# A change to a kernel

A Trainium2 kernel in Tile. Each change is traced through the code before it is run; then its result is given, and at the end why.

## The inputs

From the reference program:

~~~python
D_MODEL = 2048
BATCH = 1
SEQ = 128
DEPTH = 2
DEC_BATCH = 1
DEC_SEQ = 128
PAST_LEN = 128
GRID_W = 64
A_WIDTH = 1024
A_HEADS = 8
A_DK = A_WIDTH // A_HEADS
A_DV = A_WIDTH // A_HEADS
B_WIDTH = 1024
B_GROUPS = 4
B_CHUNK = 128
C_GROUPS = 4
SCAN_CHUNK = 64
D_FF = 5632
CONV_W = 3
N_HGRN_LAYERS = (DEPTH + 1) // 2
IN_WIDTH_0 = 5 * A_WIDTH + 2 * B_WIDTH
IN_SPLITS = (A_WIDTH, 2 * A_WIDTH, 3 * A_WIDTH, 4 * A_WIDTH, 5 * A_WIDTH, 5 * A_WIDTH + B_WIDTH)
EPS = 1e-6
kernel_name = 'hybrid_hgrn2_gmlp_fnet_convffn_diffusion_step'
_first_inputs = setup_inputs
_narrow_inputs = setup_inputs
~~~

The reference program's inputs, by name, type and shape:

~~~text
x_prompt: float32 [1, 128, 2048]
x_sample: float32 [1, 128, 2048]
state_l0_hgrn: float32 [1, 2, 8, 128, 128]
c: float32 [1, 2048]
c_ctx: float32 [2048]
mod_w_0: float32 [2048, 12288]
mod_b_0: float32 [12288]
norm1_0: float32 [2048]
w_in_0: float32 [2048, 7168]
hgrn_lb: float32 [2, 2, 1024]
hgrn_gnorm_0: float32 [128]
gmlp_vnorm_0: float32 [1024]
gmlp_ws_0: float32 [4, 128, 128]
gmlp_bs_0: float32 [4, 128]
w_out_0: float32 [2048, 2048]
norm2_0: float32 [2048]
ffn_up_0: float32 [2048, 11264]
ffn_conv_w_0: float32 [3, 11264]
ffn_conv_b_0: float32 [11264]
ffn_down_0: float32 [5632, 2048]
mod_w_1: float32 [2048, 12288]
mod_b_1: float32 [12288]
norm1_1: float32 [2048]
w_out_1: float32 [2048, 2048]
norm2_1: float32 [2048]
ffn_up_1: float32 [2048, 11264]
ffn_conv_w_1: float32 [3, 11264]
ffn_conv_b_1: float32 [11264]
ffn_down_1: float32 [5632, 2048]
final_norm: float32 [2048]
~~~

## The kernel

This version passes the check below. Parts that the changes do not touch are left out, as marked.

~~~python
from collections import deque
from contextlib import ExitStack
import numpy as np
import concourse.bass as bass
import concourse.tile as tile
from concourse import mybir
from concourse._compat import with_exitstack
F32 = mybir.dt.float32
F32R = mybir.dt.float32r
U8 = mybir.dt.uint8
BF16 = mybir.dt.bfloat16
AF = mybir.ActivationFunctionType
ALU = mybir.AluOpType
PSUM = bass.MemoryType.PSUM
P = 128
D = 2048
KD = D // P
T = 256
HEADS = 8
# ... lines 20 to 25 left out
ROWS_POOL = "rows"
# ... lines 27 to 31 left out
HL_BUFS = 3
# ... lines 33 to 37 left out
BOTH = ("raw", "pieces")
SQ_DVE = 3
P_SUM = lambda nc: nc.gpsimd
SPARE = 2
THROUGH = 1
# ... lines 43 to 51 left out
DVE_MODS = {20, 24, 26, 28, 29, 32, 35, 36, 38, 44, 47}
MISC_BUFS = 3
C_N1, C_N2, C_FIN = (0, 32), (16, 48), 64
# ... lines 55 to 61 left out
class Stream:
    def __init__(self, tc, raw_pool, hl_pool):
        self.tc, self.nc, self.hl_pool = tc, tc.nc, hl_pool
        self.last_split = None
        self.pools = {"raw": raw_pool}
        self.bufs = {"raw": RAW_BUFS, "early": EARLY_BUFS, "rows": 1, "quarter": 1}
        self.steps = []
        self.units = []
# ... lines 70 to 75 left out
    def unit(self, ap, steps, pool="raw"):
        u = dict(ap=ap, left=len(steps), tile=None, pool=pool)
        if self.first and steps[0]["kind"] == "main":
            self.first -= 1
            self.units.insert(self.place, u)
            self.place += 1
        else:
            self.units.append(u)
        for s in steps:
            s["u"] = u
            self.steps.append(s)
    def mark(self):
        self.place = len(self.units)
    def to_mark(self, n):
        self.first = n
    def call(self, fn):
        self.steps.append(dict(kind="call", fn=fn))
    def run(self):
        nc = self.nc
        todo = [s for s in self.steps if s["kind"] == "main"]
        state = dict(split=0, dma=0)
        order = {p: [u for u in self.units if u["pool"] == p] for p in self.bufs}
        for of_pool in order.values():
            for i, u in enumerate(of_pool):
                u["n"] = i
        def loads():
            while state["dma"] < len(self.units):
                u = self.units[state["dma"]]
                pool = u["pool"]
                before = u["n"] - self.bufs[pool]
                if before >= 0 and order[pool][before]["left"]:
                    break
                if pool not in self.pools:
                    break
                width = 1024 if pool == "quarter" else 2048
                u["tile"] = self.pools[pool].tile([P, width], F32, tag=pool, name=pool, bufs=self.bufs[pool])
                nc.sync.dma_start(out=u["tile"][:, : u["ap"].shape[-1]], in_=u["ap"])
                state["dma"] += 1
        def used(s):
            s["u"]["left"] -= 1
            loads()
        def split_next():
            s = todo[state["split"]]
# ... lines 119 to 124 stand in the diff
            nc.scalar.copy(out=wh, in_=r)
            self.last_split = nc.vector.tensor_tensor(out=wl, in0=r, in1=wh.bitcast(F32), op=ALU.subtract).ins
            s["w"] = (wh, wl)
            state["split"] += 1
            used(s)
            return True
        def loaded(s):
            loads()
            while s["u"]["tile"] is None:
                self.next_slow() if self.slow else self.soon.popleft()()
        done = 0
        loads()
        for s in self.steps:
            if s["kind"] == "call":
                s["fn"]()
            elif s["kind"] == "ahead":
                while state["split"] < done + s["n"] and split_next():
                    pass
            elif s["kind"] == "raw":
                loaded(s)
                s["fn"](s["u"]["tile"])
                used(s)
            elif s["kind"] == "pieces":
                loaded(s)
                pieces, end = s["fn"](s["u"]["tile"])
                self.slow.extend(pieces[:-1])
                self.slow.append(lambda f=pieces[-1], s=s: (f(), used(s)))
                if end:
                    self.slow.append(end)
            else:
                while state["split"] < min(len(todo), done + HL_BUFS) and split_next():
# ... lines 156 to 159 left out
                if s["pre"]:
                    s["pre"]()
                s["fn"](*s.pop("w"))
                done += 1
                for _ in range(1 + (len(self.soon) > 3)):
# ... lines 165 to 169 left out
    def next_slow(self):
        with self.tc.issue_after(self.last_split):
# ... lines 172 to 175 left out
    def need(self, flag):
        while flag not in self.flags and (self.slow or self.soon):
            self.next_slow() if self.slow else self.soon.popleft()()
    def some(self):
        for q in (self.tails, self.bg):
            while q:
                f = q.popleft()
                if f is None:
                    break
                f()
    def flush(self):
        while self.bg or self.tails:
            self.some()
        self.hurry()
# ... lines 190 to 196 left out
    def flag(self, name, queue=None):
        (self.bg if queue is None else queue).append(lambda: self.flags.add(name))
@with_exitstack
def backbone_kernel(ctx: ExitStack, tc: tile.TileContext, a: dict):
    nc = tc.nc
    const = ctx.enter_context(tc.tile_pool(name="const", bufs=1))
    raw_pool = ctx.enter_context(tc.tile_pool(name="raw", bufs=RAW_BUFS))
    hl_pool = ctx.enter_context(tc.tile_pool(name="hl", bufs=HL_BUFS))
    tmp = ctx.enter_context(tc.tile_pool(name="tmp", bufs=2))
    acc_pool = ctx.enter_context(tc.tile_pool(name="acc", bufs=ACC_BUFS, space=PSUM))
    misc_pool = ctx.enter_context(tc.tile_pool(name="misc", bufs=MISC_BUFS, space=PSUM))
    mod_pool = ctx.enter_context(tc.tile_pool(name="modacc", bufs=1, space=PSUM))
# ... lines 209 to 211 left out
    def misc():
        return misc_pool.tile([P, 512], F32, tag="misc", name="misc")
    def acc():
        return acc_pool.tile([P, 512], F32, tag="acc", name="acc")
    X = const.tile([P, KD, T], F32, name="X")
    HS = const.tile([P, KD, 516], F32R, name="HS")
    H = HS[:, :, 2:514]
    held = {}
    late = {}
    cst = const.tile([P, N_CST], F32, name="cst")
    mods = const.tile([P, 12, 2, KD], F32, name="mods")
    amul = const.tile([P, 2, KD], F32, name="amul")
    cs = const.tile([P, KD, 35], F32, name="cs")
    ident = const.tile([P, P], F32, name="ident")
# ... lines 226 to 229 left out
    st = Stream(tc, raw_pool, hl_pool)
    def open_g0():
        held["G0"] = const.tile([P, 16, 512], F32R, tag="g0", name="G0")
    def g0(i):
# ... lines 234 to 236 left out
    def setup():
# ... lines 238 to 247 left out
        top = early.tile([P, 2, HEADS], F32, tag="lbtop", name="top", bufs=1)
# ... lines 249 to 284 left out
        t = mx["zeros"] = pool.tile([P, P], F32R, tag="zeros", name="zeros")
# ... lines 286 to 291 left out
        nc.scalar.copy(out=ms[:, : n * P], in_=ps[:, : n * P])
# ... lines 293 to 299 left out
    def mod_first(kt0, n):
        ps = []
        width = n * P
        per = 2048 // width
# ... lines 304 to 313 left out
        def unit(s, u):
            def fn(raw):
                if s == 0 and u == 0:
                    ps.append(mod_bank())
                for k in range(per):
                    j = k % 4
                    nc.tensor.matmul(
                        ps[0][32 * j : 32 * j + 32, :width],
                        lhsT=cs[:, per * u + k, 3 - s : 35 - s],
                        rhs=raw[:, width * k : width * (k + 1)],
                        start=(s == 0 and u == 0 and k < 4),
                        stop=(s == 1 and u == steps - 1 and k >= per - 4),
                    )
                if s == 1 and u == steps - 1:
                    mod_close(ps[0], n, 8, store)
            return fn
# ... lines 330 to 333 left out
    def mod_section(s):
        ps = []
# ... lines 336 to 338 left out
        left = [4]
        half = []
# ... lines 341 to 361 left out
        def products(cg, u):
            def fn(raw):
                if not ps:
                    ps.append(mod_bank())
                first, last = cg == on_pe[0] and u == 0, cg == on_pe[-1] and u == 3
                for j in range(4):
                    nc.tensor.matmul(
                        ps[0][32 * j : 32 * j + 32, :],
                        lhsT=cs[:, 4 * u + j, 3 - cg : 35 - cg],
                        rhs=raw[:, 512 * j : 512 * j + 512],
                        start=first,
                        stop=last,
                    )
                if last:
                    mod_close(ps[0], 4, 8, store)
            return fn
        def sums(cg, u):
            def row(raw, g, h):
                if not half:
                    half.append(tmp.tile([P, 2, KD], F32, tag="half", name="half"))
# ... lines 382 to 396 left out
            def fn(raw):
                return [lambda h=h: two(raw, h) for h in range(2)], done if u == 3 else None
            return fn
        def quarters(cg, q, pair):
# ... lines 401 to 415 left out
            def end():
                c = slice(4 * cg, 4 * cg + 4)
                nc.vector.tensor_reduce(
                    out=mods[:, s, :, c],
                    in_=part["part"][:, :, :, c].rearrange("p q g k -> p g k q"),
                    op=ALU.add,
                    axis=mybir.AxisListType.X,
                )
                done()
            def fn(raw):
                return [lambda i=i: piece(raw, i) for i in range(2)], end if (q, pair) == (3, 1) else None
            return fn
        part = {}
        for cg in early_dve:
# ... lines 430 to 436 left out
        for _, array, (cg, u) in order:
            kind, f = ("raw", products) if array else ("pieces", sums)
            yield s, a["mod"][16 * (s - 2) + 4 * cg + u], dict(kind=kind, fn=f(cg, u))
    def cond_rows():
        rows = late["rows"] = late["pool"].tile([P, 2, D], F32, tag="wide", name="rows", bufs=1)
# ... lines 442 to 446 left out
    def quarter_rows(q):
        st.finish_slow()
        rows = mx["rows"] = held["mixers"].tile([P, 2, 512], F32, tag="rows", name="rows")
# ... lines 450 to 466 left out
    def put_mod(kind):
        if mod_todo[kind]:
            _, ap, step = mod_todo[kind].popleft()
            st.unit(ap, [step], pool="raw" if kind == "raw" else ROWS_POOL)
    def put_mods_through(s):
        for kind, todo in mod_todo.items():
            while todo and todo[0][0] <= s:
                put_mod(kind)
# ... lines 475 to 477 left out
    def share_mods(kinds):
        early_due[0] += EARLY_RATE
        while early_due[0] >= 1.0:
            early_due[0] -= 1.0
            put_early()
        for kind in kinds:
            mod_due[kind] += mod_rate[kind]
            while mod_due[kind] >= 1.0:
                mod_due[kind] -= 1.0
                put_mod(kind)
    stat = {}
    def add_square(t):
        if t == 0:
            stat["late"] = []
        if t >= 12:
            sq = late["pool"].tile([P, T], F32, tag="sq4", name="sq4", bufs=4)
            nc.scalar.activation(out=sq, in_=X[:, t], func=AF.Square)
            stat["late"].append(sq)
            return
        sq = tmp.tile([P, T], F32, tag="sq", name="sq")
        nc.gpsimd.tensor_tensor(out=sq, in0=X[:, t], in1=X[:, t], op=ALU.mult)
        if t == 0:
            nc.gpsimd.tensor_copy(out=ssum, in_=sq)
        else:
            nc.gpsimd.tensor_tensor(out=ssum, in0=ssum, in1=sq, op=ALU.add)
# ... lines 503 to 527 left out
    def sum_tokens(x, first, last):
        if first:
            stat["ps"] = misc()
        for g in range(2):
            nc.tensor.matmul(
# ... lines 533 to 537 left out
                skip_group_check=True,
            )
    def statistics():
        parts = [ssum] + stat["late"]
        for i, x in enumerate(parts):
            sum_tokens(x, i == 0, i == len(parts) - 1)
    def norm_rows():
        d = spread(rsqrt_mean(stat["ps"][:, 0:2], D, 2))
        def rows():
# ... lines 547 to 559 left out
    def put_norm(gain, sec=None, ahead=HL_BUFS):
        rows = []
# ... lines 562 to 570 left out
        st.steps.append(dict(kind="ahead", n=ahead))
        for _ in range(FILL[0]):
            put_mod("raw")
        st.call(sums)
        for _ in range(FILL[1]):
            put_mod("raw")
        st.call(lambda: rows[0]())
        for _ in range(FILL[2]):
# ... lines 579 to 582 left out
        nc.scalar.copy(out=out[:, 0], in_=src)
        nc.vector.tensor_tensor(out=out[:, 1], in0=src, in1=out[:, 0].bitcast(F32), op=ALU.subtract)
    def split(out, src):
        n = src.shape[-1]
        nc.scalar.copy(out=out[:, 0:n], in_=src)
# ... lines 588 to 592 left out
        (nc.vector if kt in SCALE_DVE else nc.gpsimd).tensor_tensor(
            out=h, in0=X[:, kt], in1=rstd, op=ALU.mult
        )
# ... lines 596 to 614 left out
    def make_u(kt):
        u = tmp.tile([P, T], F32, tag="h", name="u", bufs=H_BUFS)
        for g in range(2):
            s = slice(g * P, (g + 1) * P)
            nc.vector.tensor_scalar(
                out=u[:, s], in0=X[:, kt, s], scalar1=amul[:, g, kt : kt + 1], scalar2=None, op0=ALU.mult
            )
        split(H[:, kt], u)
    def begin_u(gain, sec):
        st.need(("mods", sec - 1))
        st.need(("mods", sec))
        set_amul(gain, sec)
        shift = mods[:, sec - 1].rearrange("p g k -> p k g")
        nc.scalar.copy(out=HS[:, :, 0:2], in_=shift)
        nc.vector.tensor_tensor(
            out=HS[:, :, 514:516], in0=shift, in1=HS[:, :, 0:2].bitcast(F32), op=ALU.subtract
        )
        for kt in range(0, 12, U_STEP):
            for k in range(kt, kt + U_STEP):
                st.bg.append(lambda k=k: make_u(k))
            st.bg.append(None)
    def pre_u(shift, made):
        rows = []
        def pre(kts):
# ... lines 639 to 647 left out
    def pre_h(shift, upto=KD, made=None):
        made = [] if made is None else made
        def pre(kts):
# ... lines 651 to 655 left out
    def t_products(ps, wh, wl, rhs, kts, first, last):
        for j in range(4):
            b, jj = divmod(j, 2)
            c = slice(j * P, (j + 1) * P)
            for i, kt in enumerate(kts):
                for n, (w, xs) in enumerate(((wh, HI), (wh, LO), (wl, HI))):
                    nc.tensor.matmul(
# ... lines 663 to 667 left out
                        skip_group_check=True,
                    )
    def u_products(ps, wh, wl, rhs, kts, first, last):
        for j in range(4):
            c = slice(j * P, (j + 1) * P)
            for kt in kts:
                w2 = wh[:, kt % 2, c], wl[:, kt % 2, c]
                for n, (w, x0, o0) in enumerate(((w2[0], 0, 0), (w2[0], 258, 2), (w2[1], 0, 0))):
                    nc.tensor.matmul(
# ... lines 677 to 681 left out
                        skip_group_check=True,
# ... lines 683 to 695 left out
    def put_unit(ap, kt0, first, last, products, rhs, ps, end, pre=None, banks=2):
        steps = []
        for half in range(ap.shape[-1] // 1024):
            kts = (kt0 + 2 * half, kt0 + 2 * half + 1)
            def fn(wh, wl, kts=kts):
                if kts[0] == first:
                    ps.clear()
                    ps.extend(acc() for _ in range(banks))
                products(ps, wh, wl, rhs, kts, first, last)
                if kts[1] == last:
                    end(ps)
# ... lines 707 to 710 left out
    def put_group(weight, index, nk, products, rhs, end, pre=None, after=None, banks=2, share=BOTH, through=None):
        ps = []
# ... lines 713 to 721 left out
    def put_mixers():
        cur = {}
        class sp:
            @staticmethod
            def tile(*args, **kw):
                return held["mixers"].tile(*args, **{"bufs": 1, **kw})
        def begin():
            st.hurry()
            early.close()
            held["mixers"] = st.pools["quarter"] = phase.enter_context(tc.tile_pool(name="mixers", bufs=1))
# ... lines 732 to 737 left out
        def store(out, ps, spill, func, queue=st.bg, front=False):
# ... lines 739 to 744 left out
            if spill is not None and func is not None:
                todo = (lambda: nc.scalar.activation(out=out, in_=out, func=func), None)
# ... lines 747 to 750 left out
        def end_z(pair):
            def end(ps, spill=None):
                if pair >= 2:
                    st.until(("head", 2 * (pair - 2) + 1))
                Z, K = zk[:, pair % 2, 0], zk[:, pair % 2, 1]
                store(Z.rearrange("p d h t -> p (d h t)"), ps, spill, AF.Sigmoid)
                def gate():
                    for d in range(2):
                        for hh in range(2):
                            h = 2 * pair + hh
                            nc.vector.tensor_scalar(
                                out=Z[:, d, hh],
                                in0=Z[:, d, hh],
                                scalar1=lb[:, 1, d, h : h + 1],
                                scalar2=lb[:, 0, d, h : h + 1],
                                op0=ALU.mult,
                                op1=ALU.add,
                            )
                def key():
                    nc.gpsimd.tensor_scalar(
                        out=K, in0=Z, scalar1=-1.0, scalar2=1.0, op0=ALU.mult, op1=ALU.add
                    )
                    nc.scalar.activation(out=Z, in_=Z, func=AF.Ln)
                st.bg.extend((gate, key, None))
                if pair % 2:
                    queue_pair(pair)
            return end
        def end_t(name, block, func):
            def end(ps, spill=None):
                if block:
                    st.until(("uses", name))
                t = cur[name] = sp.tile([P, 4, T], F32, tag=name, name=name)
                cur[name + " block"] = block
                store(t.rearrange("p j t -> p (j t)"), ps, spill, func, st.bg if name == "q" else st.tails, name == "ga")
            return end
        def end_v(block):
            def end(ps, spill=None):
                if block:
                    st.until(("uses", "v"))
                v = cur["v"] = sp.tile([P, 2, 512], F32, tag="v", name="v")
                store(v.rearrange("p g n -> p (g n)"), ps, spill, None)
                queue_pair(2 * block)
# ... lines 793 to 800 left out
        def queue_head(pair, hh, pt):
# ... lines 802 to 829 left out
            def diffs():
                Dt, E = alloc("D", [P, 2, T]), alloc("E", [P, 2, T])
                for d in range(2):
                    b = chunks(t["B"][:, d])
                    ref, end = (31, 32)[d], (63, 0)[d]
# ... lines 835 to 852 left out
                nc.gpsimd.tensor_tensor(out=t["D"], in0=K, in1=t["D"], op=ALU.mult)
# ... lines 854 to 862 left out
            def scores():
                ps, kt = misc(), misc()
                nc.tensor.matmul(ps[:, :], lhsT=mx["zeros"], rhs=H[:, 0], start=True, stop=True)
                for g in range(2):
                    for d in range(2):
                        s = slice(g * P, (g + 1) * P)
                        nc.tensor.transpose(kt[:, part(g, d)], t["E"][:, d, s], ident)
                        for ch in range(2):
                            o0 = 64 * ch
                            e, l = (0, 32) if d == 0 else (32, 0)
                            for j0, jn, i0 in ((0, 64, l), (e, 32, e)):
                                j0, i0 = o0 + j0, o0 + i0
                                nc.tensor.matmul(
# ... lines 876 to 880 left out
                                    skip_group_check=True,
# ... lines 882 to 888 left out
            def states():
# ... lines 890 to 901 left out
                for d in range(2):
                    end = (63, 0)[d]
# ... lines 904 to 923 left out
            def outputs():
                o = misc()
                for g in range(2):
# ... lines 927 to 933 left out
                    for i, (r, lhsT, rhs) in enumerate(seq):
                        nc.tensor.matmul(
# ... lines 936 to 940 left out
                            skip_group_check=True,
# ... lines 942 to 969 left out
                    nc.tensor.transpose(pt["ps"][:, i * P : (i + 1) * P], pt[("oh", i // 2)][:, c], ident)
# ... lines 971 to 986 left out
        def end_vb(block):
            def end(ps, spill=None):
# ... lines 989 to 1007 left out
                def mix(i):
# ... lines 1009 to 1021 left out
                    for ct in range(2):
# ... lines 1023 to 1034 left out
                        nc.gpsimd.tensor_tensor(out=y, in0=y, in1=u4[:, j], op=ALU.mult)
                        split(g0(SLOT_B[b8]), y)
                for f, i in ((stats, 0), (stats, 1), (mix, 0), (mix, 1)):
                    st.tails.extend((lambda f=f, i=i: f(i), None))
                st.flag(("uses", "u"), st.tails)
            return end
# ... lines 1041 to 1048 left out
        spill = const.tile([P, N_SPILL, 2, 512], F32, tag="g0", name="spill")
        pss = [[] for _ in range(N_SPILL)]
        def to_spill(i, first):
            def end(ps):
                for b in range(2):
                    if first:
                        nc.scalar.copy(out=spill[:, i, b], in_=ps[b])
                    else:
                        nc.vector.tensor_tensor(
                            out=spill[:, i, b], in0=ps[b], in1=spill[:, i, b], op=ALU.add
                        )
            return end
        kt0 = 0
        for s, n in enumerate(CHUNKS):
# ... lines 1063 to 1065 left out
            if final:
                st.call(begin)
            for i in range(N_SPILL):
                products, end = order[i]
                done = (
                    (lambda ps, i=i, end=end: end(ps, spill[:, i])) if final else to_spill(i, s == 0)
# ... lines 1072 to 1075 left out
                put_unit(ap, kt0, kt0, kt0 + n - 1, products, hk, pss[i], done)
                for m in range(n_mods):
                    if m * (N_SPILL - SPARE) // n_mods == i:
                        st.unit(*waiting.popleft(), pool="early")
                        if not waiting:
                            st.call(lambda k=kt0 + n, m=CHUNKS[s + 1]: st.soon.extend(stage_h(k, m)))
                if final:
                    share_mods(BOTH)
            if not final:
                st.call(st.hurry)
            kt0 += n
        st.call(open_g0)
        for i in range(N_SPILL, len(order)):
            products, end = order[i]
            put_group(a["w_in"], 4 * i, KD, products, hk, end)
# ... lines 1091 to 1093 left out
    def put_projection(weight, nk, rhs, sec, square, base=0, after=None, then=None):
        for cg in range(4):
            if then and cg == 3:
                put_mods_through(then[1])
                st.call(lambda: begin_u(*then))
            def end(ps, cg=cg):
                st.need(("mods", sec))
                for j in range(4):
                    t = 4 * cg + j
                    for g in range(2):
                        s = slice(g * P, (g + 1) * P)
                        z = ps[j // 2][:, (j % 2) * T + g * P : (j % 2) * T + (g + 1) * P]
                        nc.vector.scalar_tensor_tensor(
                            out=X[:, t, s],
                            in0=z,
                            scalar=mods[:, sec, g, t : t + 1],
                            in1=X[:, t, s],
                            op0=ALU.mult,
                            op1=ALU.add,
                        )
                    if square:
                        add_square(t)
                if then and cg == 3:
                    st.flush()
                    for t in range(12, KD):
                        make_u(t)
            put_group(
                weight,
                base + cg * (nk // 4),
                nk,
                t_products,
                rhs,
                end,
                None,
                after if cg == 0 else None,
                through=sec if cg == 0 else None,
                share=BOTH if cg < (SQ_DVE if square else 4) else ("raw",),
            )
    def open_late():
        late["pool"] = st.pools["rows"] = ctx.enter_context(tc.tile_pool(name="late", bufs=2))
        late["cw"] = late["pool"].tile([P, 2 * 88 * 4], F32, name="cw", bufs=1)
        nc.sync.dma_start(out=late["cw"], in_=a["cw"])
        late["pos"] = late["pool"].tile([P, 3, P], F32, name="pos", bufs=1)
        nc.sync.dma_start(out=late["pos"], in_=a["pos"])
        cond_rows()
        late["zs"] = deque()
        for i in range(3):
            z = late["pool"].tile([P, 2, 260], F32, name=f"z{i}", bufs=1)
            nc.gpsimd.memset(z, 0.0)
            late["zs"].append(z)
    def put_ffn(layer):
        cw0 = layer * 88 * 4
        def tap(c):
            return late["cw"][:, c : c + 1]
        def conv(z, ft):
            c = late["pool"].tile([P, 260], F32, tag="c", name="c", bufs=C_BUFS)
            w = cw0 + 4 * ft
            o = c[:, 0:258]
            nc.scalar.activation(
                out=o, in_=z[:, 1:259], func=AF.Identity, scale=tap(w + 1), bias=tap(w + 3)
            )
            for i in (0, 2):
                nc.vector.scalar_tensor_tensor(
                    out=o, in0=z[:, i : i + 258], scalar=tap(w + i), in1=o, op0=ALU.mult, op1=ALU.add
                )
            return c
        def rows_of(x, first):
            return x[:, first : first + 130].rearrange("p (r t) -> p r t", t=65)[:, :, 0:64]
        def scaled(z, ps):
            y = late["pool"].tile([P, 516], F32, tag="gate", name="uy")[:, 0:T]
            sh = tmp.tile([P, 2], F32, tag="ush", name="ush")
            nc.vector.tensor_tensor(out=y, in0=ps[:, 2:258], in1=rstd, op=ALU.mult)
            for g in range(2):
                nc.vector.tensor_reduce(
                    out=sh[:, g : g + 1], in_=ps[:, g : g + 259 : 258], op=ALU.add, axis=mybir.AxisListType.X
                )
            for g, out, n in ((0, z[:, 1:129], 1), (1, rows_of(z, 130), 2)):
                y3 = y[:, g * P : (g + 1) * P] if n == 1 else y[:, P:T].rearrange("p (r t) -> p r t", r=2)
                if g in EVAC_DVE:
                    nc.vector.tensor_scalar(
                        out=out, in0=y3, scalar1=sh[:, g : g + 1], scalar2=None, op0=ALU.add
# ... lines 1175 to 1182 left out
        made = []
        pres = pre_u(6 * layer + 3, made), pre_h(6 * layer + 3, made=made)
        for part, nt in enumerate(CUTS):
            for gi in range(nt // 2):
                def end(ps, gi=gi, tile0=tile0):
                    st.flush()
                    zs, cv = [], {}
                    for b in range(2):
                        z = late["zs"][0]
                        late["zs"].rotate(-1)
                        zs += [z[:, 0], z[:, 1]]
                        if len(ps) == 4:
                            for j in range(2):
                                scaled(z[:, j], ps[2 * b + j])
                            continue
                        y = ps[b].rearrange("p (j t) -> p j t", j=2)
                        nc.scalar.copy(out=z[:, :, 1:129], in_=y[:, :, 0:P])
                        for j in range(2):
                            nc.scalar.copy(
                                out=rows_of(z[:, j], 130), in_=y[:, j, P:T].rearrange("p (r t) -> p r t", r=2)
                            )
                    def task(j):
                        cv[j] = conv(zs[j], tile0 + 2 * gi + j % 2 + (NFT if j >= 2 else 0))
                    def gate(j):
                        both = late["pool"].tile([P, 516], F32, tag="gate", name="gate")
                        sg, y = both[:, 0:260], both[:, 260:516]
                        nc.scalar.activation(out=sg[:, 0:258], in_=cv[j][:, 0:258], func=AF.Silu)
                        nc.gpsimd.tensor_tensor(
                            out=y[:, 0:P], in0=sg[:, 0:P], in1=cv[j + 2][:, 0:P], op=ALU.mult
                        )
                        nc.gpsimd.tensor_tensor(
                            out=y[:, P:T].rearrange("p (r t) -> p r t", r=2),
                            in0=rows_of(sg, 129),
                            in1=rows_of(cv[j + 2], 129),
                            op=ALU.mult,
                        )
                        split(g0(2 * gi + j), y)
                    for f, j in ((task, 0), (task, 2), (gate, 0), (task, 1), (task, 3), (gate, 1)):
                        st.bg.extend((lambda f=f, j=j: f(j), None))
                n = tile0 // 2 + gi
                put_group(
                    a["up"][layer],
                    base_up,
                    KD,
                    u_products if n == 0 else t_products,
                    hk,
                    end,
                    pres[n] if n < 2 else None,
                    banks=4 if n == 0 else 2,
                    share=BOTH if n >= SHARE_FROM else (),
                )
                base_up += 4
            put_projection(a["down"][layer], nt, g0, 6 * layer + 5, part == 2, base_down)
            base_down += nt
            tile0 += nt
    def put_fourier():
        d = []
        def dft(raw):
            d.append(late["pool"].tile([P, 2, 4, 256], F32R, tag="wide", name="dft", bufs=1))
            split_pair(d[0], raw[:, 0:1024].rearrange("p (k n) -> p k n", k=4))
        st.call(st.finish_slow)
        st.unit(a["dft"], [dict(kind="raw", fn=dft)])
        def stage1(n):
            cg, g = divmod(n, 2)
            ps = acc()
            hi, lo = slice(g * P, (g + 1) * P), slice(T + g * P, T + (g + 1) * P)
            for k in range(4):
                for m, (xs, w) in enumerate(((hi, 0), (lo, 0), (hi, 1))):
                    nc.tensor.matmul(
                        ps[:, T * (k // 2) : T * (k // 2) + T],
                        lhsT=H[:, 4 * cg + k, xs],
                        rhs=d[0][:, w, k],
                        start=(k == 0 and m == 0),
                        stop=(k == 3 and m == 2),
# ... lines 1257 to 1304 stand in the diff
        def step(n):
            if n < 8:
                made.append(stage1(n))
# ... lines 1308 to 1320 stand in the diff
                nc.vector.scalar_tensor_tensor(
                    out=X[:, kt], in0=X[:, kt], scalar=vec(C_FIN + kt), in1=rstd, op0=ALU.mult, op1=ALU.mult
                )
            else:
                nc.scalar.mul(X[:, kt], X[:, kt], vec(C_FIN + kt))
                nc.gpsimd.tensor_tensor(out=X[:, kt], in0=X[:, kt], in1=rstd, op=ALU.mult)
            if kt % 2 == 1:
                eng = nc.sync if kt % 4 == 1 else nc.scalar
                eng.dma_start(out=a["out_y"][:, kt - 1 : kt + 1], in_=X[:, kt - 1 : kt + 1])
    early = ExitStack()
    st.pools["early"] = early.enter_context(tc.tile_pool(name="early", bufs=EARLY_BUFS))
    setup()
    for n, (ap, steps) in enumerate(mod_first(0, CHUNKS[0])):
        st.unit(ap, steps, pool=("raw", "early")[n % 2])
    st.call(lambda: (st.soon.extend(stage_h(0, CHUNKS[0])), st.hurry()))
    mod_rate.update(raw=RATES[0][0], pieces=RATES[0][1])
    put_mixers()
    early_through()
    def reload_x():
        st.finish_slow()
        st.flush()
        phase.close()
# ... lines 1343 to 1356 stand in the diff
    st.call(finish)
    st.run()
def _host(inputs):
    x = {k: np.asarray(v) for k, v in inputs.items()}
    def per_channel(v):
        return v.reshape(-1, P).T
    def units(w, order):
        k, n = w.shape[0], len(order)
        w = w[:, order].reshape(k // 512, 4, P, n // 512, 512)
        return np.ascontiguousarray(w.transpose(3, 0, 2, 1, 4)).reshape(-1, P, 2048)
    a = {}
    cst = []
    for l in range(2):
        cst += [per_channel(x[f"norm1_{l}"]), per_channel(x[f"norm2_{l}"])]
    cst.append(per_channel(x["final_norm"]))
    cst += [per_channel(x[f"mod_b_{l}"]) for l in range(2)]
    cw = []
    for l in range(2):
        taps = np.concatenate([x[f"ffn_conv_w_{l}"], x[f"ffn_conv_b_{l}"][None]], 0)
        cw.append(taps.reshape(4, 2 * NFT, P).transpose(2, 1, 0).reshape(P, -1))
    a["cw"] = np.concatenate(cw, 1)
    cst.append(x["hgrn_lb"].reshape(2, 2, HEADS, P).transpose(3, 0, 1, 2).reshape(P, 32))
    cst.append(x["hgrn_gnorm_0"].reshape(P, 1))
    cst.append(per_channel(x["gmlp_vnorm_0"]))
    a["cond"] = np.stack([per_channel(x["c_ctx"]), per_channel(x["c"][0])], 1)
    a["crow"] = np.concatenate([x["c_ctx"], x["c"][0]])[None]
    a["cst"] = np.concatenate(cst, 1)
    assert a["cst"].shape == (P, N_CST)
    a["x"] = np.concatenate(
        [x[n][0].reshape(P, KD, P).transpose(2, 1, 0) for n in ("x_prompt", "x_sample")], 2
# ... lines 1387 to 1390 left out
    plain = np.arange(D)
    mod = []
    for l in range(2):
        w = x[f"mod_w_{l}"]
        for i in range(6):
            for cg in range(4):
                v = w[:, D * i + 512 * cg : D * i + 512 * cg + 512]
                rows = 4 * (6 * l + i) + cg in DVE_MODS
                mod.append(v.T.reshape(4, P, D) if rows else units(v, np.arange(512)))
    a["mod"] = np.concatenate(mod[8:], 0)
    w = np.stack([x["mod_w_0"][:, 512 * i : 512 * i + 512] for i in EARLY_DVE])
    a["modq"] = w.reshape(-1, 4, 512, 2, 2, P).transpose(1, 0, 3, 5, 4, 2).reshape(4, -1, P, 1024)
    mod, c0 = [], 0
    for n in CHUNKS:
        for i in range(2):
            w = x["mod_w_0"][:, D * i + c0 : D * i + c0 + n * P].reshape(-1, 16 // n, P, n * P)
            mod.append(w.transpose(0, 2, 1, 3).reshape(-1, P, 2048))
        c0 += n * P
    a["mod0"] = np.concatenate(mod, 0)
    head = np.arange(P)
    def cols(base, tiles):
        return np.concatenate([base + P * t + head for t in tiles])
    A = 1024
    order = []
    for b in range(2):
        blk = range(4 * b, 4 * b + 4)
        def z(pair):
            hs = (2 * pair, 2 * pair + 1)
            return np.concatenate([cols(A, hs), cols(2 * A, hs)])
        order += [z(2 * b), cols(0, blk), cols(3 * A, blk)]
        rest = [z(2 * b + 1), cols(4 * A, blk)]
        order += rest if b == 0 else rest[::-1]
        order += [cols(5 * A, blk), cols(6 * A, blk)]
    a["w_in"] = units(x["w_in_0"], np.concatenate(order))
    rows = np.empty(D, np.int64)
# ... lines 1426 to 1437 stand in the diff
        for i in range(NFT // 2):
            order += [cols(0, (2 * i, 2 * i + 1)), cols(FF, (2 * i, 2 * i + 1))]
        ups.append(units(x[f"ffn_up_{l}"], np.concatenate(order)))
        w = x[f"ffn_down_{l}"]
        cuts = np.cumsum(CUTS[:-1]) * P
        downs.append(np.concatenate([units(v, plain) for v in np.split(w, cuts)]))
    a["up"], a["down"] = np.stack(ups), np.stack(downs)
    a["ident"] = np.eye(P, dtype=np.float32)
    j, i = np.arange(P)[:, None], np.arange(P)[None, :]
    same = (j // 64) == (i // 64)
    fwd, bwd = same & (j <= i), same & (j >= i)
    a["cmask"] = np.concatenate([fwd, bwd, fwd, bwd], 1).astype(np.float32)
    ang = 2 * np.pi * ((j * i) % P) / P
    a["pos"] = (np.stack([np.cos(ang), -np.sin(ang), np.sin(ang)], 1) / 256).astype(np.float32)
    ang = 2 * np.pi * (np.outer(np.arange(256), np.arange(257)) % 512) / 512
    even = [np.cos(ang[:, 0:257:2]), np.sin(ang[:, 2:256:2])]
    odd = [np.cos(ang[:, 1:256:2]), np.sin(ang[:, 1:256:2])]
    dft = np.stack([np.concatenate(x, 1) for x in (even, odd)]).astype(np.float32)
    a["dft"] = dft.reshape(4, P, 256).transpose(1, 0, 2).reshape(P, 1024)
    return {k: np.ascontiguousarray(v) for k, v in a.items()}
_OUTS = {"out_y": (P, KD, T), "out_s": (HEADS, P, 2, P)}
def kernel(**inputs):
# ... lines 1460 to 1463 left out
    for name, v in _host(inputs).items():
        arrays[f"in_{name}"] = v
        a[name] = nc.dram_tensor(
            f"in_{name}", v.shape, mybir.dt.from_np(v.dtype), kind="ExternalInput"
        ).ap()
    for name, shape in _OUTS.items():
        a[name] = nc.dram_tensor(name, shape, F32, kind="ExternalOutput").ap()
# ... lines 1471 to 1474 left out
    y = np.asarray(y).transpose(2, 1, 0).reshape(2, 1, P, D)
    s = np.asarray(s).transpose(2, 0, 1, 3)[None]
    return np.ascontiguousarray(y[0]), np.ascontiguousarray(y[1]), np.ascontiguousarray(s)
~~~

## The check

Each version is built for the chip and then run in the instruction-level simulator with its race detector on. The run must end, and the outputs must be finite and agree with the reference within bounds. A version can fail by a data race, a semaphore race, a deadlock, NaN or inf, wrong values, a read of memory that it has not written, or a refusal by the build. The simulator fills memory that was never written with NaN and refuses most reads of bytes that still belong to an earlier tile. Tile gives a tile its slot at its first write; tiles of one tag take their slots in the order in which the code first writes them, while other ready work may be reordered; a deadlock over slots is found when the kernel is built.

## Change 1, to the kernel above

~~~diff
--- before.py
+++ after.py
@@ -119,6 +119,15 @@
             raw = s["u"]["tile"]
             if raw is None:
                 return False
+            if s["half"] is None:
+                r = raw.rearrange("p (m k n) -> p m k n", m=2, k=2)
+                both = [self.hl_pool.tile([P, 2, 512], F32, tag=t, name=f"{t}m") for t in ("wh", "wl")]
+                for out, op in zip(both, (ALU.add, ALU.subtract)):
+                    self.last_split = nc.vector.tensor_tensor(out=out, in0=r[:, 0], in1=r[:, 1], op=op).ins
+                s["w"] = tuple(both)
+                state["split"] += 1
+                used(s)
+                return True
             wh = self.hl_pool.tile([P, 2, 512], F32R, tag="wh", name="wh")
             wl = self.hl_pool.tile([P, 2, 512], F32R, tag="wl", name="wl")
             r = raw[:, s["half"] * 1024 : (s["half"] + 1) * 1024].rearrange("p (k n) -> p k n", k=2)
@@ -1257,48 +1266,51 @@
                         skip_group_check=True,
                     )
             ab = late["pool"].tile([P, 516], F32, tag="gate", name="ab")
-            a3 = late["pool"].tile([P, P], F32, tag="a3", name="a3")
             nc.scalar.copy(out=ab[:, 0:128], in_=ps[:, 0:128])
             nc.gpsimd.memset(ab[:, 128:129], 0.0)
             nc.scalar.copy(out=ab[:, 129:512], in_=ps[:, 129:512])
-            nc.vector.tensor_copy(out=a3[:, 0:1], in_=ps[:, 128:129])
-            nc.vector.tensor_copy(out=a3[:, 1:P], in_=ps[:, 1:P])
-            return ab, a3
-        def stage2(n, ab, a3):
+            nc.vector.tensor_copy(out=late["top"][:, g, cg : cg + 1], in_=ps[:, 128:129])
+            return ab
+        def stage2(n, ab):
             cg, g = divmod(n, 2)
             y = misc()
-            for i, parts in enumerate(
-                (
-                    ((ab[:, 0:128], 0), (ab[:, 128:256], 1)),
-                    ((a3, 0), (ab[:, 128:256], 2)),
-                    ((ab[:, 256:384], 0),),
-                    ((ab[:, 384:512], 1),),
+            for i, (w, p0, p1) in enumerate(((0, 0, 65), (1, 1, 64))):
+                for par in range(2):
+                    o = 130 * i + (p1 - p0) * par
+                    nc.tensor.matmul(
+                        y[:, o : o + p1 - p0],
+                        lhsT=ab[:, T * par + P * i : T * par + P * i + P],
+                        rhs=late["pos"][:, w, p0:p1],
+                        start=True,
+                        stop=True,
+                    )
+            kt = slice(2 * cg, 2 * cg + 2)
+            nc.scalar.copy(
+                out=late["even"][:, kt, 65 * g : 65 * g + 65], in_=y[:, 0:130].rearrange("p (k n) -> p k n", k=2)
+            )
+            nc.vector.tensor_copy(
+                out=late["odd"][:, kt, 63 * g : 63 * g + 63], in_=y[:, 130:256].rearrange("p (k n) -> p k n", k=2)
+            )
+        def stage2_top():
+            y = misc()
+            for g in range(2):
+                nc.tensor.matmul(
+                    y[:, 65 * g : 65 * g + 65],
+                    lhsT=late["top"][:, g],
+                    rhs=late["pos"][:, 0, 0:65],
+                    start=True,
+                    stop=True,
                 )
-            ):
-                for j, (l, w) in enumerate(parts):
-                    nc.tensor.matmul(
-                        y[:, i * P : (i + 1) * P],
-                        lhsT=l,
-                        rhs=late["pos"][:, w],
-                        start=(j == 0),
-                        stop=(j == len(parts) - 1),
-                    )
-            s = slice(g * P, (g + 1) * P)
-            odd = late["pool"].tile([P, 2, P], F32, tag="odd", name="odd")
-            nc.scalar.copy(out=odd[:, 1], in_=y[:, 3 * P : 4 * P])
-            nc.vector.tensor_tensor(out=odd[:, 0], in0=y[:, 2 * P : 3 * P], in1=odd[:, 1], op=ALU.add)
-            nc.vector.tensor_tensor(out=odd[:, 1], in0=y[:, 2 * P : 3 * P], in1=odd[:, 1], op=ALU.subtract)
-            for i, yv in ((0, y[:, 0:T].rearrange("p (i n) -> p i n", i=2)), (2, odd)):
-                out = held["G0"][:, 4 * cg + i : 4 * cg + i + 2]
-                nc.scalar.copy(out=out[:, :, s], in_=yv)
-                nc.vector.tensor_tensor(
-                    out=out[:, :, T + g * P : T + (g + 1) * P],
-                    in0=yv,
-                    in1=out[:, :, s].bitcast(F32),
-                    op=ALU.subtract,
-                )
+            nc.scalar.copy(out=late["even"][:, 8], in_=y[:, 0:130])
         def begin():
             st.flush()
+            room = const.tile([P, 16 * 512], F32, tag="g0", name="fnet")
+            late["even"] = room[:, 0 : 9 * 130].rearrange("p (k n) -> p k n", k=9)
+            late["odd"] = room[:, 1280 : 1280 + 8 * 126].rearrange("p (k n) -> p k n", k=8)
+            late["top"] = room[:, 2560 : 2560 + T].rearrange("p (g n) -> p g n", g=2)
+            late["wtop"] = room[:, 3072 : 3072 + D]
+            nc.gpsimd.memset(room[:, 2560 : 3072 + D], 0.0)
+            nc.scalar.dma_start(out=late["wtop"][0:4], in_=a["w_top"])
             for kt in range(2):
                 make_folded(kt, 6)
         made = []
@@ -1308,13 +1320,85 @@
             if n < 6:
                 make_folded(4 * (n // 2 + 1) + n % 2, 6)
             if n:
-                stage2(n - 1, *made.pop(0))
+                stage2(n - 1, made.pop(0))
+            if n == 8:
+                stage2_top()
         st.call(begin)
         for n in range(9):
             st.call(lambda n=n: step(n))
             for _ in range(FNET_MODS[n]):
                 put_mod("raw")
         st.call(cond_rows)
+    def put_fourier_out():
+        def products(ps, ws, wd, kts, cg):
+            for j in range(4):
+                b, jj = divmod(j, 2)
+                c = slice(j * P, (j + 1) * P)
+                todo = [(m, T * jj + 130 * m, w[:, i, c], x[:, kt])
+                        for i, kt in enumerate(kts)
+                        for m, (w, x) in enumerate(((ws, late["even"]), (wd, late["odd"])))]
+                if kts[0] == 0:
+                    top = late["wtop"][:, 512 * cg + j * P : 512 * cg + (j + 1) * P]
+                    todo.insert(0, (0, T * jj, top, late["even"][:, 8]))
+                for n, (m, o, w, x) in enumerate(todo):
+                    nc.tensor.matmul(
+                        ps[b][:, o : o + (130, 126)[m]],
+                        lhsT=w,
+                        rhs=x,
+                        start=(kts[0] == 0 and n == 0 and jj == 0),
+                        stop=(kts[0] == 6 and n == len(todo) - 1 and jj == 1),
+                        skip_group_check=True,
+                    )
+        def end(ps, cg):
+            st.need(("mods", 8))
+            for b in range(2):
+                v = ps[b].rearrange("p (j n) -> p j n", j=2)
+                even = v[:, :, 0:130].rearrange("p j (g n) -> p j g n", g=2)
+                odd = v[:, :, 130:256].rearrange("p j (g n) -> p j g n", g=2)
+                oc = late["pool"].tile([P, 2, 2, 63], F32, tag="oc", name="oc")
+                y = late["pool"].tile([P, 516], F32, tag="gate", name="fy")[:, 0:512].rearrange(
+                    "p (j g n) -> p j g n", j=2, g=2
+                )
+                nc.scalar.copy(out=oc, in_=odd)
+                nc.scalar.copy(out=y[:, :, :, 0:128:64], in_=even[:, :, :, 0:65:64])
+                nc.vector.tensor_tensor(out=y[:, :, :, 1:64], in0=even[:, :, :, 1:64], in1=oc, op=ALU.add)
+                nc.vector.tensor_tensor(
+                    out=y[:, :, :, 127:64:-1], in0=even[:, :, :, 1:64], in1=oc, op=ALU.subtract
+                )
+                for j in range(2):
+                    t = 4 * cg + 2 * b + j
+                    for g in range(2):
+                        s = slice(g * P, (g + 1) * P)
+                        nc.vector.scalar_tensor_tensor(
+                            out=X[:, t, s],
+                            in0=y[:, j, g],
+                            scalar=mods[:, 8, g, t : t + 1],
+                            in1=X[:, t, s],
+                            op0=ALU.mult,
+                            op1=ALU.add,
+                        )
+                    add_square(t)
+            if cg == 3:
+                st.flush()
+                for t in range(12, KD):
+                    make_u(t)
+        for cg in range(4):
+            if cg == 3:
+                put_mods_through(10)
+                st.call(lambda: begin_u(C_N2[1], 10))
+            ps = []
+            for u in range(4):
+                def fn(ws, wd, ps=ps, u=u, cg=cg):
+                    if u == 0:
+                        ps.clear()
+                        ps.extend(acc() for _ in range(2))
+                    products(ps, ws, wd, (2 * u, 2 * u + 1), cg)
+                    if u == 3:
+                        end(ps, cg)
+                st.unit(a["w_out1"][4 * cg + u], [dict(kind="main", half=None, fn=fn, pre=None)])
+                share_mods(BOTH if cg < SQ_DVE else ("raw",))
+                if cg == 0 and u == 4 - THROUGH:
+                    put_mods_through(8)
     def finish():
         for kt in range(KD):
             if kt % 3 < 2:
@@ -1343,14 +1427,15 @@
         open_late()
         nc.scalar.dma_start(out=X, in_=a["x"])
     mod_rate.update(raw=RATES[1][0], pieces=RATES[1][1])
-    put_projection(a["w_out"][0], KD, g0, 2, True, after=reload_x, then=(C_N2[0], 4))
+    put_projection(a["w_out"], KD, g0, 2, True, after=reload_x, then=(C_N2[0], 4))
     mod_rate.update(raw=RATES[2][0], pieces=RATES[2][1])
     put_ffn(0)
     put_mods_through(7)
     put_norm(C_N1[1], 7)
     put_fourier()
     mod_rate.update(raw=RATES[3][0], pieces=RATES[3][1])
-    put_projection(a["w_out"][1], KD, g0, 8, True, then=(C_N2[1], 10))
+    put_fourier_out()
+    st.call(open_g0)
     mod_rate.update(raw=RATES[4][0], pieces=RATES[4][1])
     put_ffn(1)
     put_norm(None, ahead=0)
@@ -1426,12 +1511,13 @@
     for t in range(8):
         rows[SLOT_A[t] * P : (SLOT_A[t] + 1) * P] = P * t + head
         rows[SLOT_B[t] * P : (SLOT_B[t] + 1) * P] = A + P * t + head
-    p = np.arange(P)
-    m = np.concatenate([2 * p, np.where(p == 0, 256, 512 - 2 * p), 2 * p + 1, 511 - 2 * p])
-    rows1 = np.concatenate([512 * cg + m for cg in range(4)])
-    a["w_out"] = np.stack(
-        [units(x["w_out_0"][rows], plain), units(x["w_out_1"][rows1], plain)]
-    )
+    a["w_out"] = units(x["w_out_0"][rows], plain)
+    w = x["w_out_1"].reshape(4, 512, D)
+    mirror = np.concatenate([np.zeros((4, 1, D), np.float32), w[:, 510:256:-2]], 1)
+    w1 = np.stack([np.stack([w[:, 0:256:2], w[:, 1:256:2]], 1), np.stack([mirror, w[:, 511:256:-2]], 1)], 1)
+    w1 = w1.reshape(4, 2, 2, P, 4, 512).transpose(4, 0, 3, 1, 2, 5)
+    a["w_out1"] = w1.reshape(16, P, 2048)
+    a["w_top"] = w[:, 256]
     ups, downs = [], []
     for l in range(2):
         order = []
~~~

### Trace

1. Hunks in order.
- `split_next`: a branch for `half is None` makes F32 tiles under hl tags "wh"/"wl", as the sum and difference of the two raw halves.
- Fourier `stage1`: drops `a3` and writes column 128 to `late["top"]`.
- `stage2`: four matmuls into a misc bank, evacuated to `late["even"]`/`late["odd"]`; `stage2_top` is new; `begin` opens `room` under tag "g0".
- `put_fourier_out`: 16 units, accumulation in two acc banks per cg, and an `end` that rebuilds 128 positions from 65 + 63.
- Driver: `w_out` is unstacked and `open_g0` is called before `put_ffn(1)`. Host: `w_out1` and `w_top`.

2. Split branch. `raw` is [P,2048], viewed as m=2, k=2, n=512. `r[:, 0]` is columns 0..1023 and `r[:, 1]` is 1024..2047. ALU.add goes to wh and ALU.subtract to wl, each 1024 fp32, the same 4 KiB as the F32R tiles of the tag. Both inputs are SBUF at partition 0. `left` is 1 for a one-step unit, so `used(s)` frees the raw slot after both reads are traced. The main branch then does `s["fn"](*s.pop("w"))`, and `fn(ws, wd, ps=..., u=..., cg=...)` takes two positionals. `pre` is None and is tested. One wh and one wl per step against HL_BUFS = 3 is the old rhythm.

3. Host layout against that view. `mirror` is one zero row plus `w[:, 510:256:-2]`, that is 510..258, 127 rows, total 128. The odd mirror, 511..257, has 128. The stack is (4, m, parity, 128, D); the reshape and `transpose(4, 0, 3, 1, 2, 5)` give (out cg, frequency cg, p, m, parity, n). Unit `4 * cg + u` thus holds output block cg and frequency group u, columns ordered m, parity, n, as the split expects. `w_top` is (4, 2048), row 256 of each group. The removed `p` and `rows1` have no later printed reader.

4. Algebra. For frequency f, Y = E + O, with E from cosines and O from pos[1] = -sin; for 512-f the sine changes sign, so Y = E - O. The product is E(w[f]+w[512-f]) + O(w[f]-w[512-f]), which is ws with even and wd with odd. Frequency 0 has mirror zero and a zero sine column (`memset(ab[:, 128:129])`). Frequency 256 has sin(pi n) = 0 along channels, so only its cosine enters, through top. It is counted once because both mirrors exclude it.

5. `stage2`, group n=0: i=0 writes y columns 0:65 and 65:130, from `ab[:, 0:128]` and `ab[:, 256:384]` (cosines). i=1 writes 130:193 and 193:256, from 128:256 and 384:512 (sines), positions 1..63. Could four start=True matmuls in one bank spoil one another? PSUM in the Trainium skill says first_mm clears bits, not data; each product is a single matmul, so nothing accumulates later. Destinations: kt 2cg and 2cg+1, columns 65g and 63g. At n=8, `stage2(7)` fills the last pair, then `stage2_top` reads top columns written by n=0..7. `made.pop(0)` now passes a single `ab`, matching the signature.

6. `room` is 8192 fp32 = 32 KiB, as G0 (16*512). even ends at 1170, odd spans 1280..2288, top 2560..2816, wtop 3072..5120. The memset covers 2560..5120, so rows 4..127 of wtop and columns 4..127 of top are zeros before the 4-row DMA and the column writes; Tile orders those overlaps. even block 8 is a copy of all 128 rows of y. Each matmul operand is therefore written.

7. Does the g0 slot free? Layer-0 down reads of G0 are traced before `st.call(begin)`. The last room reads are the cg=3 products, traced before `st.call(open_g0)`. No stale `held["G0"]` use sits between in printed lines. No cycle.

8. Accumulation. u=0, j=0: the top matmul has start=True and writes 0:130; even adds there, and the first odd finds clear bits in 130:256 and overwrites. j=1 has no start: 256:386 and 386:512 are clear, so overwrite then add. j=2 repeats in bank 1. Middle u=1 only adds. u=3 sets stop at the last jj=1 matmul. lhsT and rhs are both fp32, N ≤ 130. Correct on written bits.

9. `end`. oc copies both 63-wide odds. y gets 0 and 64 from even 0 and 64, 1..63 as E+O, and `127:64:-1`, that is 127..65 (63 elements), as E-O. All 128 are written before X reads them. Each tensor_tensor has one PSUM input. Is a backward step legal? VectorE in the skill names step ±1 as a pattern; how the slice syntax builds it is not stated. even has three free dims (j 256, g 65, n 1), while y's j and g merge.

10. Space. oc adds 1008 B per slot; a3 (512 B) and odd (1024 B) go. "gate" stays at 516 columns. Total falls.

11. Mods section 8: does `st.need(("mods", 8))` hold at cg 0? `put_mods_through(8)` is called at u == 3, after `st.unit` for u=3, so its steps come after the main step whose `fn` calls `end`. `need` returns once slow and soon are empty, flag or no flag. Top-up units placed there would come too late, and `mods[:, 8]` would be read unwritten. It is harmless only if section 8 was already placed by shares in layer-0 FFN, FILL, FNET_MODS and u=0..2. FILL, FNET_MODS, RATES and `put_group`'s own placement of `through` are left out. Section 8 has 8 raw and 8 pieces units (32 and 35 in DVE_MODS). The printed lines do not decide it; the rates are unchanged, so it stays a risk.

12. Section 10 for `begin_u` is put before the cg=3 units, as in `put_projection`. HS is rewritten there after stage1's reads of H. `add_square` and the `make_u` tail match the old order.

13. Weighing. Algebra, layouts, written bits, slot reuse and space close. The riskiest new access is `mods[:, 8, g, t : t + 1]` behind `st.need(("mods", 8))`; it holds if earlier shares placed the section. Next is the reversed slice. No printed line forces a failure, so a pass is forecast, with an unwritten read as the main alternative.

Verdict before the run: it passes the check (chance of passing: 69 in 100).

### Result

The version passed the check. It also gave the right result on a Trainium2 chip.

## Why change 1 passed

A near version was refused by the build:

~~~text
ValueError: Not enough space for pool "late" with 68.0625 kb per partition, max_allocated=0 in MemoryType.SB. There was 53.71875 kb per partition left
  Pool allocated at kernel.py:1142
  line 1557, in kernel: backbone_kernel(tc, a)
~~~

From that version to this one:

~~~diff
--- before.py
+++ after.py
@@ -1146,11 +1146,4 @@
         nc.sync.dma_start(out=late["pos"], in_=a["pos"])
         cond_rows()
-        late["even"] = late["pool"].tile([P, 9, 130], F32, name="even", bufs=1)
-        late["odd"] = late["pool"].tile([P, 8, 126], F32, name="odd", bufs=1)
-        late["top"] = late["pool"].tile([P, 2, P], F32, name="top", bufs=1)
-        nc.gpsimd.memset(late["top"], 0.0)
-        late["wtop"] = late["pool"].tile([P, D], F32, name="wtop", bufs=1)
-        nc.gpsimd.memset(late["wtop"], 0.0)
-        nc.sync.dma_start(out=late["wtop"][0:4], in_=a["w_top"])
         late["zs"] = deque()
         for i in range(3):
@@ -1312,4 +1305,11 @@
         def begin():
             st.flush()
+            room = const.tile([P, 16 * 512], F32, tag="g0", name="fnet")
+            late["even"] = room[:, 0 : 9 * 130].rearrange("p (k n) -> p k n", k=9)
+            late["odd"] = room[:, 1280 : 1280 + 8 * 126].rearrange("p (k n) -> p k n", k=8)
+            late["top"] = room[:, 2560 : 2560 + T].rearrange("p (g n) -> p g n", g=2)
+            late["wtop"] = room[:, 3072 : 3072 + D]
+            nc.gpsimd.memset(room[:, 2560 : 3072 + D], 0.0)
+            nc.scalar.dma_start(out=late["wtop"][0:4], in_=a["w_top"])
             for kt in range(2):
                 make_folded(kt, 6)
@@ -1436,4 +1436,5 @@
     mod_rate.update(raw=RATES[3][0], pieces=RATES[3][1])
     put_fourier_out()
+    st.call(open_g0)
     mod_rate.update(raw=RATES[4][0], pieces=RATES[4][1])
     put_ffn(1)
~~~

The break came closest over SBUF space. The near version held four fixed tiles in pool "late". Per partition, `even` takes 9*130*4 = 4680 B, `odd` 8*126*4 = 4032 B, `top` 1024 B and `wtop` 8192 B. That is 17928 B, about 17.5 KiB. The message gives 68.0625 kb wanted against 53.71875 left, 14.34375 short. Without the four tiles the pool needs about 50.5, so it fits.

This version carves them from `room = const.tile([P, 16 * 512], F32, tag="g0", name="fnet")`. Its 32 KiB equal `G0`'s [16, 512] of 4 bytes, and const has `bufs=1`, so the tag adds no bytes. The slices end at 1170, 2288, 2816 and 5120 of 8192 elements and do not overlap.

The reuse is sound because the layer-0 down products read `G0` before `st.call(begin)`, the Fourier products are the last printed readers of `room`, and `st.call(open_g0)` precedes `put_ffn(1)`, whose `split(g0(2 * gi + j), y)` needs a fresh `G0`.

The deciding rule, that a pool must fit the space left, comes from the message. That one tag shares its slots comes from the code, where `spill` and `G0` already do so.

The trace in hindsight. The forecast was right. Steps 6, 7 and 10 decided it: `room` matches `G0`'s 32 KiB, the slot's readers finish before each reopening, and "late" gains 1008 B per slot for `oc` while losing 1536 B (`a3` 512, `odd` 1024). Step 11 leaned on left-out lines (`FILL`, `FNET_MODS`, `RATES`, the body of `put_group`). The pass and the chip's right result settle that section 8 of `mods` was written in time in these runs. They also settle step 9's doubt: the slice `127:64:-1` builds and gives right values.

To carry over. When a change adds phase-long SBUF buffers, add their bytes to the pool that opens them; if they are placed in another tensor's tagged slot instead, check that the slot is no smaller, that the old tensor's last reads come before it, and that the tensor is reopened before its next use.
